# Hybrid layer: state-space mixer, attention, cross attention, and routed mixture of experts

A Trainium2 kernel in raw Bass, and a series of changes to it. Each change is traced through the code, then its result is given.

The kernel runs one program per engine and orders them with explicit semaphores. After the mixer, attention and cross attention, the tokens and their gates are stored to `tg`, and 64 experts are worked through in passes of 128 slots each, passes after the first only if `needs_pass` finds an expert with more tokens. In a pass the pool engine copies an index column into `ixb`, gathers token rows into `xg`, and scatters finished rows from `yo`; the tensor engine transposes the rows and does the gate, up and down matmuls. The scalar and vector engines empty PSUM, form the hidden rows and apply the gates. Counts on `xg_ld`, `e_xtr`, `e_gc`, `e_y`, `e_yea`, `e_yev`, `y_out` and `s_pool` tie these steps together.

## The inputs

The reference program's inputs, by name, type and shape:

~~~text
x: float32 [1, 512, 1024]
mem: float32 [1, 256, 1024]
positions: int32 [1, 512]
g_mix: float32 [1, 1024]
w_in: float32 [1, 1024, 2048]
a_re: float32 [1, 32, 64]
a_im: float32 [1, 32, 64]
log_dt: float32 [1, 32]
b_re: float32 [1, 32, 64, 16]
b_im: float32 [1, 32, 64, 16]
c_re: float32 [1, 32, 16, 64]
c_im: float32 [1, 32, 16, 64]
d_skip: float32 [1, 512]
w_glu: float32 [1, 512, 512]
g_ssm_out: float32 [1, 512]
lam_q1: float32 [1, 64]
lam_k1: float32 [1, 64]
lam_q2: float32 [1, 64]
lam_k2: float32 [1, 64]
g_sub: float32 [1, 128]
w_out: float32 [1, 1024, 1024]
g_x: float32 [1, 1024]
g_mem: float32 [1, 1024]
wq_x: float32 [1, 1024, 1024]
wk_x: float32 [1, 1024, 1024]
wv_x: float32 [1, 1024, 1024]
wo_x: float32 [1, 1024, 1024]
g_ffn: float32 [1, 1024]
w_router: float32 [1, 1024, 64]
router_bias: float32 [1, 64]
w_gate: float32 [1, 64, 1024, 256]
w_up: float32 [1, 64, 1024, 256]
w_down: float32 [1, 64, 256, 1024]
ws_gate: float32 [1, 1024, 256]
ws_up: float32 [1, 1024, 256]
ws_down: float32 [1, 256, 1024]
g_final: float32 [1024]
~~~

## The kernel

This version passes the check below. Parts that the changes do not touch are left out, as marked.

~~~python
import math
from contextlib import ExitStack
import numpy as np
import concourse.bass as bass
from concourse import mybir
ALU = mybir.AluOpType
ACT = mybir.ActivationFunctionType
AX = mybir.AxisListType
F32 = mybir.dt.float32
I32 = mybir.dt.int32
U32 = mybir.dt.uint32
P = 128
D = 1024
S = 512
NT = S // P
NC_D = D // P
SW = 512
G, GC, NS = 32, 16, 64
NPR = G // 2
CH = 8
NCH = S // CH
HEADS, DQ = 4, 64
MEM = 256
NE, TOPK, NG, KG = 64, 8, 8, 4
PER = NE // NG
DE = 256
SLOTS = P
PASSES = S // SLOTS
EPS = 1e-6
LAMBDA0 = 0.8 - 0.6 * math.exp(0.0)
BIG = 1e30
GELU_C = math.sqrt(2.0 / math.pi)
TWO_PI = 2.0 * math.pi
# ... lines 34 to 36 left out
ROUND = 12582912.0
PI_MAX = 3.1415925
C_ID, C_ONE, C_CAUSAL, C_FREQ, C_SLOT, C_BEFORE = 0, 128, 192, 320, 352, 356
NCONST = 420
def shape_constants():
    c = np.zeros((P, NCONST), np.float32)
    c[:, C_ID:C_ID + P] = np.eye(P)
    c[:, C_ONE:C_ONE + NE] = 1.0
    q, k = np.arange(P)[:, None], np.arange(P)[None, :]
    c[:, C_CAUSAL:C_CAUSAL + P] = np.where(k <= q, 0.0, -BIG)
    c[:, C_FREQ:C_FREQ + DQ // 2] = 10000.0 ** (-np.arange(0, DQ, 2) / DQ)
    for i in range(NT):
        c[:, C_SLOT + i] = S * TOPK + 1 - TOPK * (P * i + np.arange(P))
    a, b = np.arange(NG)[:, None], np.arange(NG)[None, :]
    c[:, C_BEFORE:C_BEFORE + NG * NG] = (b < a).astype(np.float32).ravel()
    return c
INPUTS = ["x", "mem", "positions", "g_mix", "w_in", "a_re", "a_im", "log_dt", "b_re", "b_im", "c_re", "c_im",
# ... lines 54 to 56 left out
R_LDT, R_ARE, R_AIM, R_GMIX, R_GX, R_GMEM, R_GFFN, R_GSSM, R_GSUB, NROWS = 0, 16, 32, 48, 56, 64, 72, 80, 84, 85
def hybrid_layer(nc, t, consts, out):
    ctx = ExitStack()
    def sb(name, shape, dt=F32):
        return ctx.enter_context(nc.sbuf_tensor(name, shape, dt))
    def sem(name):
        return ctx.enter_context(nc.semaphore(name))
# ... lines 64 to 74 left out
    ps = ctx.enter_context(nc.psum_tensor("ps", [P, 8, 512], F32))
# ... lines 76 to 81 left out
    causal = cst[:, C_CAUSAL:C_CAUSAL + P]
    def view(base, off, *dims):
        n = int(np.prod(dims))
        v = base[:, off:off + n]
        names = "abcd"[:len(dims)]
        if len(dims) == 1:
            return v
        return v.rearrange("p (%s) -> p %s" % (" ".join(names), " ".join(names)),
                           **{k: d for k, d in zip(names, dims)})
    K = 256
# ... lines 92 to 132 left out
    TGW = D + NE
    tg = nc.dram_tensor("tokens_gates", (S, TGW), F32, kind="Internal").ap()
    yr = nc.dram_tensor("expert_rows", (S * TOPK, D), F32, kind="Internal").ap()
    blocks = []
    def half_blocks(name, ncb):
        w = t[name][0]
        for cb in range(ncb):
            for hf in range(2):
                src = w[hf * 512:(hf + 1) * 512, cb * 512:(cb + 1) * 512].rearrange("(c p) n -> p c n", p=P)
                blocks.append((name, cb, hf, [(lambda v: v.rearrange("p (c n) -> p c n", c=4), src)]))
# ... lines 143 to 160 left out
    for i, b in enumerate(blocks):
        run[i % 3] += 16 * len(b[3])
        dw_target.append(run[i % 3])
    dw_half = sem("dw_first_half_used")
    s_x = sem("x_loaded")
    s_cst = sem("consts_loaded")
    s_prow = sem("param_rows_loaded")
    s_ldt = sem("log_dt_loaded")
    s_ldtw = sem("log_dt_spread")
    s_par = sem("ssm_params_loaded")
    s_misc = sem("misc_loaded")
    s_dve = sem("dve_step")
    s_dvt = sem("dve_tail_step")
    s_act = sem("act_step")
    s_pool = sem("pool_step")
    s_idx = sem("index_columns_used")
    s_sq = sem("squares_ready")
    s_var = sem("variance_ready")
    s_sd = sem("deviation_ready")
    s_nrm = sem("normed_ready")
    s_tf = sem("turned_filled")
    s_tea = sem("turned_evac_act")
    s_tev = sem("turned_evac_dve")
    s_pc = sem("param_cols_filled")
    s_pce = sem("param_cols_ready")
    s_trig = sem("angles_ready")
    s_sin = sem("sines_ready")
    s_ex = sem("ssm_exp_ready")
    s_dtm = sem("ssm_rate_ready")
    s_z = sem("z_filled")
    s_zu = sem("z_uv_evac")
    s_zq = sem("z_qk_roped")
    s_un = sem("u_chunked")
    s_un2 = sem("u_regrouped")
# ... lines 195 to 267 left out
    s_vt = sem("slot_values_turned")
    s_srt = sem("slots_sorted")
    s_srf = sem("slots_turned")
    s_tab = sem("slot_tables_ready")
    s_sh = sem("shared_filled")
    s_shs = sem("shared_silu_ready")
    s_shh = sem("shared_hidden_ready")
    s_sht = sem("shared_turned")
    s_she = sem("shared_turned_evac")
    s_shd = sem("shared_down_filled")
    s_h3 = sem("h3_ready")
    ring_ld = [sem(f"expert_weights{i}") for i in range(4)]
    xg_ld = [sem(f"gathered{i}") for i in range(4)]
    y_out = [sem(f"rows_scattered{i}") for i in range(2)]
    e_xtr = sem("e_tokens_turned")
    e_xta = sem("e_tokens_evac_act")
    e_xtv = sem("e_tokens_evac_dve")
    e_gc = sem("e_gate_copied")
    e_gu = sem("e_gate_up_filled")
    e_si = sem("e_silu_ready")
    e_hid = sem("e_hidden_ready")
    e_ht = sem("e_hidden_turned")
    e_hte = sem("e_hidden_turned_evac")
    e_y = sem("e_down_filled")
    e_yea = sem("e_down_evac_act")
    e_yev = sem("e_down_evac_dve")
    s_fz = sem("gather_buffers_zeroed")
    s_rows = sem("all_rows_scattered")
    s_yl = [sem(f"rows_loaded{i}") for i in range(3)]
# ... lines 297 to 303 left out
    for name, cb, hf, _ in blocks:
        if hf == 0 and (name, cb, 1) in index:
            firsts += 1
            release.append((dw_half, firsts))
        else:
            s_done, n = done_of[name]
            ends[s_done.name] = ends.get(s_done.name, 0) + n
            release.append((s_done, ends[s_done.name]))
    tp = view(z, 0, NT, D)
    scr = view(z, 16 * K, 12, NT * NE)
    grow = view(ya, 0, D)
    rbias = view(ya, D, NE)
    wr = view(ya, D + NE, NC_D, NE)
    gw = view(scr[:, 0, :], 0, NT, NE)
    tv = view(z, 28 * K, S)
    ts_ = view(z, 30 * K, SLOTS)
    tabs = sb("tabs", [P, 2, NE], U32)
    ixb = sb("ixb", [P, 6], U32)
    gcb = sb("gcb", [P, 4])
    sha = view(tok, 0, NT, DE)
    shat = view(tok, D, 2, S)
    xg = [act_t[:, b * TGW:(b + 1) * TGW] for b in range(3)] + [tok[:, 0:TGW]]
    hid = [tok[:, TGW + b * DE:TGW + (b + 1) * DE] for b in range(2)]
    slu = [tok[:, TGW + (2 + b) * DE:TGW + (3 + b) * DE] for b in range(2)]
    htt = [view(tok, TGW + (4 + b) * DE, 2, P) for b in range(2)]
    xtt = [view(z, b * 4 * K, NC_D, P) for b in range(2)]
    yo = [view(z, (8 + b * 4) * K, D) for b in range(2)]
    def ring_wgu(j):
        return ring[:, j, 0:4096].rearrange("p (u c n) -> p u c n", u=2, c=NC_D)
    def ring_wd(j):
        return ring[:, j, 4096:6144].rearrange("p (c n) -> p c n", c=2)
    block = ctx.enter_context(nc.Block())
    def needs_pass(eng, p):
        return eng.If(eng.value_load(ti[0:1, 0:1], min_val=0, max_val=S) > SLOTS * p)
    def scattered(e, j):
        if isinstance(e, int):
            return 16 * (e // 2)
        return (e - j) * 8 + 16 * (j // 2)
    def gathered(e, j):
        if isinstance(e, int):
            return 16 * (e // 4) + 16
        return (e - j) * 4 + 16
    def load_expert(sp, e, j):
        for u, name in enumerate(("w_gate", "w_up")):
            sp.dma_start(ring_wgu(j)[:, u], t[name][0][e].rearrange("(p c) n -> p c n", c=NC_D)
                         ).then_inc(ring_ld[j], 16)
        sp.dma_start(ring_wd(j), t["w_down"][0][e].rearrange("(p c) n -> p c n", c=2)).then_inc(ring_ld[j], 16)
    @block.sync
    def _(sp):
        sp.dma_start(cst[:], consts).then_inc(s_cst, 16)
        for i in range(NT):
            sp.dma_start(h[:, i, :], t["x"][0, i * P:(i + 1) * P, :]).then_inc(s_x, 16)
        for r, name, n in ((R_ARE, "a_re", 16), (R_AIM, "a_im", 16)):
            sp.dma_start(prow[r:r + n, :], t[name][0].rearrange("(k a) p -> k (a p)", a=2)).then_inc(s_prow, 16)
# ... lines 358 to 361 left out
        def load_block(i):
            if i >= 3:
                sp.wait_ge(*release[i - 3])
            for place, src in blocks[i][3]:
                sp.dma_start(place(dw[:, i % 3, :]), src).then_inc(dw_loaded[i % 3], 16)
# ... lines 367 to 378 left out
        sp.dma_start(ti[:, 0:NT], t["positions"].rearrange("b (i p) -> p (b i)", p=P),
                     allow_slow_non_contiguous=True).then_inc(s_misc, 16)
        for n, name in enumerate(("lam_q1", "lam_k1", "lam_q2", "lam_k2")):
            sp.dma_start(rsc[:, n * DQ:(n + 1) * DQ],
# ... lines 383 to 385 left out
        for i in range(NT):
            sp.wait_ge(s_zu, i + 1)
            if i == 0:
                sp.wait_ge(s_tf, NC_D)
            sp.dma_start(un[i * 16:(i + 1) * 16, :, :], z3[:, i, 0:SW]).then_inc(s_un, 16)
        sp.wait_ge(s_ke, 8)
        for s in range(1, CH):
# ... lines 393 to 396 left out
        for i in range(NT):
            sp.dma_start(y3[:, i, :], un[i * 16:(i + 1) * 16, :, :]).then_inc(s_yt, 16)
        sp.dma_start(dsk, t["d_skip"].to_broadcast([P, SW])).then_inc(s_yt, 16)
        for m in range(2):
            sp.dma_start(memn[:, m, :], t["mem"][0, m * P:(m + 1) * P, :]).then_inc(s_mem, 16)
# ... lines 402 to 412 left out
        for i in range(NT):
            sp.wait_ge(s_tp, i + 1)
            sp.dma_start(tg[i * P:(i + 1) * P, 0:D], tp[:, i, :]).then_inc(s_tg, 16)
        sp.wait_ge(s_gw, 1)
        sp.dma_start(tg.rearrange("(i p) n -> p i n", p=P)[:, :, D:TGW], gw).then_inc(s_tg, 16)
        load_expert(sp, 3, 3)
        with sp.Fori(0, NE // 4 - 1) as it:
            for j in range(4):
                sp.wait_ge(e_y, it * 4 + (j + 1))
                load_expert(sp, it * 4 + (4 + j), j)
        sp.wait_ge(s_cnti, 1)
        for p in range(1, PASSES):
            with needs_pass(sp, p):
                with sp.Fori(0, NE // 4) as it:
                    for j in range(4):
                        sp.wait_ge(e_y, it * 4 + (NE * p - 3 + j))
                        load_expert(sp, it * 4 + j, j)
        sp.wait_ge(s_rows, 1)
# ... lines 431 to 443 left out
    def _(pe):
        def turn(done, n_tok=NT, src=None, dst_waits=()):
            for c in range(NC_D):
                for i in range(n_tok):
                    if c == 0:
                        for s, v in dst_waits[i]:
                            pe.wait_ge(s, v)
                    ins = pe.transpose(ps[:, c, i * P:(i + 1) * P], src[:, i, c * P:(c + 1) * P], ident)
                ins.then_inc(done, 1)
        def dense(keys, bank0, nj, lhs, rhs, done, m=P, n=512, bank_waits=()):
            for q, key in enumerate(keys):
# ... lines 455 to 458 left out
                for j in range(nj):
                    if q == 0 and j < len(bank_waits):
                        for s, v in bank_waits[j]:
                            pe.wait_ge(s, v)
# ... lines 463 to 469 left out
        def w4(w):
            return w.rearrange("p (c n) -> p c n", c=4)
        def tokens_lhs(w, c, c4, j):
            return at3[:, c, j * P:(j + 1) * P]
        def weight_rhs(w, c, c4, j):
            return w4(w)[:, c4, :]
        pe.wait_ge(s_cst, 16)
        pe.wait_ge(s_prow, 16 * 8)
        pe.wait_ge(s_ldtw, 1)
        pe.transpose(ps[:, 7, 0:NROWS], prow[0:NROWS, :], ident[0:NROWS, 0:NROWS]).then_inc(s_pc, 1)
        pe.wait_ge(s_par, 16 * 12)
        for ri in range(2):
# ... lines 482 to 488 left out
        for cb in range(4):
# ... lines 490 to 495 left out
            else:
                waits = [[(s_zq, i + 1)] for i in range(NT)]
            dense([("w_in", cb, 0), ("w_in", cb, 1)], 4 * (cb % 2), NT, tokens_lhs, weight_rhs, s_z,
                  bank_waits=waits)
        pe.wait_ge(s_bbar, 1)
        pe.wait_ge(s_cab, 8)
        for k in range(NPR):
            if k == 0:
                pe.wait_ge(s_zq, 8)
            if k == 8:
                pe.wait_ge(s_zu, 8)
# ... lines 507 to 567 left out
        def scores(u):
            i, hd = divmod(u, HEADS)
            if u >= 2:
                pe.wait_ge(s_e, 2 * (u - 1))
            for m in range(2):
                rows = slice(m * DQ, (m + 1) * DQ)
                ins = pe.matmul(ps[:, 2 * (u % 2) + m, 0:(i + 1) * P], qt[rows, hd, i * P:(i + 1) * P],
                                kt[rows, hd, 0:(i + 1) * P], start=True, stop=True)
            ins.then_inc(s_sc, 1)
# ... lines 577 to 593 left out
        NU = NT * HEADS
# ... lines 595 to 641 left out
        def cross_scores(i):
            if i >= 2:
                pe.wait_ge(s_ce, 4 * (i - 1))
            for hd in range(4):
                for c in range(2):
                    ins = pe.matmul(ps[:, 2 * (i % 2) + hd // 2, (hd % 2) * MEM:(hd % 2 + 1) * MEM],
                                    qx[:, 2 * hd + c, i * P:(i + 1) * P], kx[:, 2 * hd + c, :],
                                    start=(c == 0), stop=(c == 1))
            ins.then_inc(s_cs, 1)
# ... lines 651 to 701 left out
        for cb in range(2):
            if cb == 1:
                pe.wait_ge(s_srt, 1)
                pe.wait_ge(s_cnti, 1)
                pe.transpose(ps[:, 0, 0:NE], ts_[0:NE, :], ident[0:NE, 0:NE]).then_inc(s_srf, 1)
            for i in range(NT):
                if cb == 1:
# ... lines 709 to 714 left out
        def down(j, waits):
            for s, v in waits:
                pe.wait_ge(s, v)
            for n in range(2):
                for c in range(2):
                    ins = pe.matmul(ps[:, 5 + n, :], htt[j % 2][:, c, :], ring_wd(j)[:, c, n * 512:(n + 1) * 512],
                                    start=(c == 0), stop=(c == 1))
            ins.then_inc(e_y, 1)
        def expert(e, j, it, first=False, last=False):
            pe.wait_ge(ring_ld[j], it * 48 + 48)
            pe.wait_ge(e_xta, e + 1)
            pe.wait_ge(e_xtv, e + 1)
            for c in range(NC_D):
                ins = pe.matmul(ps[:, 2 + j % 2, :], xtt[j % 2][:, c, :], ring_wgu(j)[:, :, c, :],
                                start=(c == 0), stop=(c == NC_D - 1))
            ins.then_inc(e_gu, 1)
            if not last:
                pe.wait_ge(xg_ld[(j + 1) % 4], it * 16 + 16 * (1 + (j + 1) // 4))
                for c in range(NC_D):
                    ins = pe.transpose(ps[:, c // 4, (c % 4) * P:(c % 4 + 1) * P],
                                       xg[(j + 1) % 4][:, c:D:NC_D], ident)
                ins.then_inc(e_xtr, 1)
            if not first:
                pe.wait_ge(e_hte, e)
                if not (isinstance(e, int) and e == 1):
                    pe.wait_ge(e_yea, e - 1)
                    pe.wait_ge(e_yev, e - 1)
                down((j - 1) % 4, ())
            pe.wait_ge(e_hid, e + 1)
            for c in range(2):
                ins = pe.transpose(ps[:, 4, c * P:(c + 1) * P], hid[j % 2][:, c:DE:2], ident)
            ins.then_inc(e_ht, 1)
        def one_pass(p):
            base, itb = NE * p, NE // 4 * p
            pe.wait_ge(xg_ld[0], 16 * (NE // 4 * p + 1))
            if p == 0:
                pe.wait_ge(s_shh, NT)
            for c in range(NC_D):
                ins = pe.transpose(ps[:, c // 4, (c % 4) * P:(c % 4 + 1) * P], xg[0][:, c:D:NC_D], ident)
            ins.then_inc(e_xtr, 1)
            for j in range(4):
                expert(base + j, j, itb, first=(j == 0))
            with pe.Fori(1, NE // 4 - 1) as it:
                for j in range(4):
                    expert(it * 4 + (base + j), j, it + itb)
            for j in range(4):
                expert(base + NE - 4 + j, j, itb + NE // 4 - 1, last=(j == 3))
            down(3, [(e_hte, base + NE), (e_yea, base + NE - 1), (e_yev, base + NE - 1)])
        pe.wait_ge(s_tab, 1)
        pe.wait_ge(s_h3, 2 * NT)
        one_pass(0)
        for p in range(1, PASSES):
            with needs_pass(pe, p):
                pe.wait_ge(s_srt, p + 1)
                pe.transpose(ps[:, 0, 0:NE], ts_[0:NE, :], ident[0:NE, 0:NE]).then_inc(s_srf, 1)
                pe.wait_ge(s_tab, p + 1)
                one_pass(p)
    @block.scalar
    def _(act):
        steps = [0]
        def link(ins):
            steps[0] += 1
            ins.then_inc(s_act, 1)
            act.wait_ge(s_act, steps[0])
        def squares(base, n_tile, src, junk, width, waits):
            for i in range(n_tile):
                for s, v in waits[i]:
                    act.wait_ge(s, v)
                act.activation(junk[:, i, 0:width], src[:, i, 0:width], ACT.Square, accum_out=st[:, base + i:base + i + 1]
                               ).then_inc(s_sq, 1)
        def roots(n, a, b):
            act.wait_ge(s_var, n)
            act.activation(st[:, b], st[:, a], ACT.Sqrt).then_inc(s_sd, 1)
        def turned(first, gain, n_tok, dst):
            for c in range(0, NC_D, 2):
                act.wait_ge(s_tf, first + c + 1)
                if gain is None:
                    act.activation(dst[:, c, :], ps[:, c, 0:n_tok], ACT.Copy).then_inc(s_tea, 1)
                else:
                    act.activation(dst[:, c, :], ps[:, c, 0:n_tok], ACT.Copy, scale=gain[:, c:c + 1]).then_inc(s_tea, 1)
# ... lines 795 to 816 left out
        for i in range(NT):
            act.wait_ge(s_z, i + 1)
            act.activation(z3[:, i, 0:SW], ps[:, i, :], ACT.Copy).then_inc(s_zu, 1)
        act.wait_ge(s_zero, 2)
        for ri in range(2):
# ... lines 822 to 829 left out
        for i in range(NT):
            act.wait_ge(s_z, 12 + i + 1)
            act.activation(z3[:, i, 3 * SW:4 * SW], ps[:, 4 + i, :], ACT.Copy).then_inc(s_zu, 1)
        act.wait_ge(s_zero, 3)
        for b in range(8):
# ... lines 835 to 860 left out
        for u in range(NT * HEADS):
# ... lines 862 to 872 left out
            if hd == HEADS - 1:
                act.wait_ge(s_o, i + 1)
                act.wait_ge(s_yt, 16 * (NT + 1))
                act.activation(tok3[:, i, SW:D], ps[:, 6 + i % 2, :], ACT.Copy).then_inc(s_oe, 1)
        act.wait_ge(s_oe, NT)
        for i in range(NT):
# ... lines 879 to 931 left out
        for i in range(NT):
            act.wait_ge(s_sh, i + 1)
            if i == 0:
                act.wait_ge(s_tf, 40)
                act.wait_ge(s_tp, NT)
            act.activation(sha[:, i, :], ps[:, 4 + i, 0:DE], ACT.Silu).then_inc(s_shs, 1)
        act.wait_ge(s_sht, 1)
        act.activation(shat[:, 0, :], ps[:, 2, :], ACT.Copy).then_inc(s_she, 1)
        def expert(e, j, first=False, last=False):
            act.wait_ge(e_gu, e + 1)
            act.activation(slu[j % 2], ps[:, 2 + j % 2, 0:DE], ACT.Silu).then_inc(e_si, 1)
            if not last:
                act.wait_ge(e_xtr, e + 2)
                act.activation(xtt[(j + 1) % 2][:, 0:4, :], ps[:, 0, :].rearrange("p (c n) -> p c n", c=4), ACT.Copy
                               ).then_inc(e_xta, 1)
            if not first:
                down_out(e - 1, (j - 1) % 4)
        def down_out(e, j):
            act.wait_ge(e_y, e + 1)
            if not (isinstance(e, int) and e < 2):
                act.wait_ge(y_out[j % 2], scattered(e, j))
            act.activation(yo[j % 2][:, 0:512], ps[:, 5, :], ACT.Copy).then_inc(e_yea, 1)
        def one_pass(p):
            base = NE * p
            act.wait_ge(e_xtr, base + 1)
            act.activation(xtt[0][:, 0:4, :], ps[:, 0, :].rearrange("p (c n) -> p c n", c=4), ACT.Copy
                           ).then_inc(e_xta, 1)
            for j in range(4):
                expert(base + j, j, first=(j == 0))
            with act.Fori(1, NE // 4 - 1) as it:
                for j in range(4):
                    expert(it * 4 + (base + j), j)
            for j in range(4):
                expert(base + NE - 4 + j, j, last=(j == 3))
            down_out(base + NE - 1, 3)
        act.wait_ge(s_tg, 16 * (NT + 1))
        act.wait_ge(s_cnti, 1)
        one_pass(0)
        for p in range(1, PASSES):
            with needs_pass(act, p):
                one_pass(p)
        for i in range(NT):
            act.wait_ge(s_red, i + 1)
            act.activation(tok3[:, i, :], h[:, i, :], ACT.Square, accum_out=st[:, i:i + 1]).then_inc(s_sq, 1)
            roots(7 + i, slice(i, i + 1), slice(8 + i, 9 + i))
    @block.vector
    def _(dve):
        steps, chain = [0], [s_dve]
        def link(ins):
            steps[0] += 1
            ins.then_inc(chain[0], 1)
            dve.wait_ge(chain[0], steps[0])
        def mul(o, a, b):
            return dve.tensor_tensor(o, a, b, ALU.mult)
        def add(o, a, b):
            return dve.tensor_tensor(o, a, b, ALU.add)
        def sub(o, a, b):
            return dve.tensor_tensor(o, a, b, ALU.subtract)
        def rstd(n, var, width, dev, r):
            link(dve.tensor_scalar(var, var, 1.0 / width, EPS, ALU.mult, ALU.add))
            dve.sem_inc(s_var, 1)
            dve.wait_ge(s_sd, n)
            q = st2[:, 40:40 + r.shape[1]]
            link(dve.reciprocal(r, dev))
            link(mul(q, r, r))
            link(mul(q, q, var))
            link(dve.tensor_scalar(q, q, -0.5, 1.5, ALU.mult, ALU.add))
            link(mul(r, r, q))
        def reduce_angle(x, k, rs, rc):
            link(dve.tensor_scalar(k, x, 1.0 / TWO_PI, ROUND, ALU.mult, ALU.add))
            link(dve.tensor_scalar(k, k, ROUND, None, ALU.subtract))
            link(dve.scalar_tensor_tensor(out=rs, in0=k, scalar=-PI_1, in1=x, op0=ALU.mult, op1=ALU.add))
            link(dve.scalar_tensor_tensor(out=rs, in0=k, scalar=-PI_2, in1=rs, op0=ALU.mult, op1=ALU.add))
            link(dve.scalar_tensor_tensor(out=rs, in0=k, scalar=-PI_3, in1=rs, op0=ALU.mult, op1=ALU.add))
            link(dve.tensor_scalar(rs, rs, PI_MAX, -PI_MAX, ALU.min, ALU.max))
            link(dve.scalar_tensor_tensor(out=rc, in0=rs, scalar=-1.0, in1=rs, op0=ALU.mult, op1=ALU.max))
            return dve.tensor_scalar(rc, rc, -1.0, math.pi / 2, ALU.mult, ALU.add)
        def cmul(o, a, b, s4):
            mul(s4[0], a[0], b[0])
            mul(s4[1], a[1], b[1])
            mul(s4[2], a[0], b[1])
            link(mul(s4[3], a[1], b[0]))
            sub(o[0], s4[0], s4[1])
            link(add(o[1], s4[2], s4[3]))
        def normed(src, r):
            for i in range(NT):
                dve.tensor_scalar(tok3[:, i, :], src[:, i, :], r[:, i:i + 1], None, ALU.mult).then_inc(s_nrm, 1)
        def turned(first, gain, n_tok, dst):
            for c in range(1, NC_D, 2):
                dve.wait_ge(s_tf, first + c + 1)
                dve.tensor_scalar(dst[:, c, :], ps[:, c, 0:n_tok], gain[:, c:c + 1], None, ALU.mult).then_inc(s_tev, 1)
        dve.wait_ge(s_ldt, 16)
        dve.tensor_copy(prow[R_LDT:R_LDT + 16, :].rearrange("k (a p) -> k a p", a=2),
# ... lines 1025 to 1044 left out
        flat = csn[:].rearrange("p t i f -> p t (i f)")
        reduce_angle(flat[:, 0], rsc[:, 0:P], flat[:, 1], flat[:, 0]).then_inc(s_trig, 1)
        dve.wait_ge(s_ex, 3)
        link(sub(st[:, 42:43], st[:, 41:42], st[:, 40:41]))
# ... lines 1049 to 1102 left out
        link(mul(k4(ab[0]), up[1], cc[1]))
        sub(t1, t1, ab[0]).then_inc(s_ca, 1)
        dve.wait_ge(s_ca, 1)
        mul(k4(ab[1]), up[1], cc[0])
        link(mul(k4(ab[0]), up[0], cc[1]))
        dve.scalar_tensor_tensor(out=ab[1], in0=ab[1], scalar=-1.0, in1=ab[0], op0=ALU.mult, op1=ALU.subtract
                                 ).then_inc(s_ca, 1)
        def rope(cb):
            for i in range(NT):
                dve.wait_ge(s_z, 4 * cb + i + 1)
                x = ps[:, 4 * (cb % 2) + i, :].rearrange("p (m h f) -> p m h f", m=8, h=2)
                o = z3[:, i, cb * SW:(cb + 1) * SW].rearrange("p (m h f) -> p m h f", m=8, h=2)
                r = rsc.rearrange("p (m h f) -> p m h f", m=8, h=2)
                cos = csn[:, 0, i, :].unsqueeze(1).to_broadcast([P, 8, 32])
                sin = csn[:, 1, i, :].unsqueeze(1).to_broadcast([P, 8, 32])
                for a in range(2):
                    mul(o[:, :, a, :], x[:, :, a, :], cos)
                if cb > 1 or i:
                    dve.wait_ge(s_zq, 4 * (cb - 1) + i)
                dve.scalar_tensor_tensor(out=r[:, :, 0, :], in0=x[:, :, 1, :], scalar=-1.0, in1=sin,
                                         op0=ALU.mult, op1=ALU.mult)
                link(mul(r[:, :, 1, :], x[:, :, 0, :], sin))
                add(z3[:, i, cb * SW:(cb + 1) * SW], z3[:, i, cb * SW:(cb + 1) * SW], rsc).then_inc(s_zq, 1)
        dve.wait_ge(s_sin, 4)
        rope(1)
        dve.wait_ge(s_cab, 8)
        mul(k4(ab[0]), dn[0], bb[0])
        link(mul(k4(t1), dn[1], bb[1]))
        link(sub(ab[0], ab[0], t1))
        mul(k4(ab[1]), dn[0], bb[1])
        link(mul(k4(t1), dn[1], bb[0]))
        add(ab[1], ab[1], t1).then_inc(s_ab, 1)
        dve.wait_ge(s_ab, 1)
        rope(2)
        e8 = [smt[8], smt[9]]
# ... lines 1138 to 1200 left out
        def row_max(u):
            i = u // HEADS
            n = (i + 1) * P
            sc = ps[:, 2 * (u % 2):2 * (u % 2) + 2, 0:n]
            mx = st[:, 44 + 2 * (u % 2):46 + 2 * (u % 2)]
            dve.wait_ge(s_sc, u + 1)
            link(add(sc[:, :, i * P:n], sc[:, :, i * P:n], causal.unsqueeze(1).to_broadcast([P, 2, P])))
            link(dve.tensor_reduce(mx, sc, AX.X, ALU.max))
            dve.tensor_scalar(mx, mx, -(DQ ** -0.5), None, ALU.mult).then_inc(s_mx, 1)
        def weights(u):
            i = u // HEADS
# ... lines 1212 to 1252 left out
        for i in range(NT):
            dve.tensor_scalar(tok3[:, i, 0:SW], gl[2][:, i, :], st2[:, i:i + 1], None, ALU.mult).then_inc(s_cat, 1)
        dve.wait_ge(s_sq, 10)
        rstd(4, st[:, 4:6], D, st[:, 12:14], st2[:, 0:2])
        for m in range(2):
            dve.tensor_scalar(memn[:, m, :], memn[:, m, :], st2[:, m:m + 1], None, ALU.mult).then_inc(s_memn, 1)
        turned(8, pcol[:, R_GMEM:R_GMEM + 8], MEM, memt)
        for q in range(4):
# ... lines 1261 to 1265 left out
        turned(16, gcat, S, at3)
        def residual(filled, ready, first=0, bank=lambda n: n):
            for n in range(first, first + 8):
                cb, i = divmod(n, NT)
                hh = h[:, i, cb * 512:(cb + 1) * 512]
                dve.wait_ge(filled, n + 1)
                add(hh, hh, ps[:, bank(n), :]).then_inc(ready, 1)
# ... lines 1273 to 1280 left out
        def cross_max(i):
            mx = st[:, 16 + 4 * (i % 2):20 + 4 * (i % 2)]
            dve.wait_ge(s_cs, i + 1)
            link(dve.tensor_reduce(mx, ps[:, 2 * (i % 2):2 * (i % 2) + 2, :].rearrange("p b (h n) -> p (b h) n", h=2),
                                   AX.X, ALU.max))
            dve.tensor_scalar(mx, mx, -(256 ** -0.5), None, ALU.mult).then_inc(s_cm, 1)
        cross_max(0)
        for i in range(NT):
# ... lines 1289 to 1347 left out
        link(mul(r3[9], r3[9], st2[:, 4:8].unsqueeze(2).to_broadcast([P, NT, NE])))
        dve.tensor_scalar(r[0], r[9], 2.5, None, ALU.mult).then_inc(s_gw, 1)
        for i in range(NT):
            dve.wait_ge(s_shs, i + 1)
            mul(sha[:, i, :], sha[:, i, :], ps[:, 4 + i, DE:2 * DE]).then_inc(s_shh, 1)
        dve.wait_ge(s_cntf, 1)
        link(dve.tensor_reduce(st2[0:NE, 60:61], ps[0:NE, 0, 0:NE], AX.X, ALU.max))
        dve.tensor_copy(ti[0:NE, 0:1], st2[0:NE, 60:61]).then_inc(s_cnti, 1)
        def slot_table():
            for q in range(SLOTS // 8):
                link(dve.max(out=ts_[0:NE, 8 * q:8 * q + 8], in_=tv[0:NE, :]))
                ins = dve.match_replace(out=tv[0:NE, :], in_to_replace=ts_[0:NE, 8 * q:8 * q + 8],
                                        in_values=tv[0:NE, :], imm_value=0.0)
                if q < SLOTS // 8 - 1:
                    link(ins)
            ins.then_inc(s_srt, 1)
        def addresses(p):
            dve.wait_ge(s_srf, p + 1)
            link(dve.tensor_scalar(r[10][:, 0:NE], ps[:, 0, 0:NE], -1.0, float(S * TOPK), ALU.mult, ALU.add))
            link(dve.tensor_copy(tabs[:, 1, :], r[10][:, 0:NE]))
            dve.tensor_scalar(tabs[:, 0, :], tabs[:, 1, :], 3, None, ALU.logical_shift_right).then_inc(s_tab, 1)
        dve.wait_ge(s_vt, 1)
        link(dve.tensor_copy(tv[0:NE, :], ps[0:NE, 1, :]))
# ... lines 1371 to 1376 left out
                addresses(0)
            hh = h[:, i, cb * 512:(cb + 1) * 512]
            dve.wait_ge(s_shd, n + 1)
            add(hh, hh, ps[:, 4 + i, :]).then_inc(s_h3, 1)
        def down_out(e, j):
            dve.wait_ge(e_y, e + 1)
            if not (isinstance(e, int) and e < 2):
                dve.wait_ge(y_out[j % 2], scattered(e, j))
            dve.tensor_copy(yo[j % 2][:, 512:D], ps[:, 6, :]).then_inc(e_yev, 1)
        def slots_out(e, j, col):
            dve.wait_ge(e_xtr, e + 1)
            dve.tensor_copy(xtt[j % 2][:, 4:8, :], ps[:, 1, :].rearrange("p (c n) -> p c n", c=4)).then_inc(e_xtv, 1)
            dve.wait_ge(xg_ld[j], gathered(e, j))
            dve.tensor_copy(gcb[:, j:j + 1], xg[j][:, col:col + 1] if isinstance(col, int)
                            else xg[j][:, bass.ds(col, 1)]).then_inc(e_gc, 1)
        def expert(e, j, col, first=False, last=False):
            dve.wait_ge(e_si, e + 1)
            dve.wait_ge(e_gc, e + 1)
            dve.scalar_tensor_tensor(out=hid[j % 2], in0=slu[j % 2], scalar=gcb[:, j:j + 1],
                                     in1=ps[:, 2 + j % 2, DE:2 * DE], op0=ALU.mult, op1=ALU.mult).then_inc(e_hid, 1)
            if not last:
                slots_out(e + 1, (j + 1) % 4, col + 1)
            if not first:
                down_out(e - 1, (j - 1) % 4)
            dve.wait_ge(e_ht, e + 1)
            dve.tensor_copy(htt[j % 2], ps[:, 4, 0:DE].rearrange("p (c n) -> p c n", c=2)).then_inc(e_hte, 1)
        def one_pass(p):
            base = NE * p
            slots_out(base, 0, D)
            for j in range(4):
                expert(base + j, j, D + j, first=(j == 0))
            with dve.Fori(1, NE // 4 - 1) as it:
                for j in range(4):
                    expert(it * 4 + (base + j), j, it * 4 + (D + j))
            for j in range(4):
                expert(base + NE - 4 + j, j, D + NE - 4 + j, last=(j == 3))
            down_out(base + NE - 1, 3)
        one_pass(0)
        for p in range(1, PASSES):
            with needs_pass(dve, p):
                slot_table()
                addresses(p)
                one_pass(p)
        steps[0], chain[0] = 0, s_dvt
        gf = view(z, 0, D)
        rsum = view(z, D, D)
        dve.wait_ge(s_gf, 16)
        for i in range(NT):
            dve.wait_ge(s_yl[i % 3], 16 * (i // 3 + 1))
            link(dve.tensor_reduce(rsum, ringf[:, (i % 3) * 8192:(i % 3 + 1) * 8192].rearrange("p (k d) -> p d k", k=TOPK),
                                   AX.X, ALU.add))
            add(h[:, i, :], h[:, i, :], rsum).then_inc(s_red, 1)
            dve.wait_ge(s_sq, 18 + i + 1)
            rstd(7 + i, st[:, i:i + 1], D, st[:, 8 + i:9 + i], st2[:, i:i + 1])
            dve.scalar_tensor_tensor(out=h[:, i, :], in0=h[:, i, :], scalar=st2[:, i:i + 1], in1=gf,
                                     op0=ALU.mult, op1=ALU.mult).then_inc(s_fin, 1)
    @block.gpsimd
    def _(pool):
        for ri in range(2):
            pool.memset(cab[ri], 0.0).then_inc(s_zero, 1)
        pool.memset(toep, 0.0).then_inc(s_zero, 1)
        last_token, last_row = pool.to_reg(S - 1), pool.to_reg(S * TOPK - 1)
        def index_of(b, which, col, n):
            pool.tensor_copy(ixb[:, b:b + 1], tabs[:, which, col:col + 1] if isinstance(col, int)
                             else tabs[:, which, bass.ds(col, 1)]).then_inc(s_pool, 1)
            pool.wait_ge(s_pool, n)
            pool.sem_inc(s_idx, 1)
        def gather(j, col, n):
            index_of(j, 0, col, n)
            pool.indirect_dma_start(xg[j], None, tg, bass.IndirectOffsetOnAxis(ap=ixb[:, j:j + 1], axis=0),
                                    bounds_check=last_token, oob_is_err=False).then_inc(xg_ld[j], 16)
        def expert(e, j, col, tail=False):
            if not tail:
                pool.wait_ge(e_xtr, e + 1)
                pool.wait_ge(e_gc, e + 1)
                gather(j, col + 4, e * 2 + 5)
            pool.wait_ge(e_yea, e + 1)
            pool.wait_ge(e_yev, e + 1)
            index_of(4 + j % 2, 1, col, e * 2 + (5 - j if tail else 6))
            pool.indirect_dma_start(yr, bass.IndirectOffsetOnAxis(ap=ixb[:, 4 + j % 2:5 + j % 2], axis=0), yo[j % 2],
                                    None, bounds_check=last_row, oob_is_err=False).then_inc(y_out[j % 2], 16)
        def one_pass(p):
            base = NE * p
            if p:
                pool.wait_ge(e_xtr, base)
                pool.wait_ge(e_gc, base)
            for b in range(4):
                gather(b, b, 2 * base + 1 + b)
            for j in range(4):
                expert(base + j, j, j)
            with pool.Fori(1, NE // 4 - 1) as it:
                for j in range(4):
                    expert(it * 4 + (base + j), j, it * 4 + j)
            for j in range(4):
                expert(base + NE - 4 + j, j, NE - 4 + j, tail=True)
            for b in range(2):
                pool.wait_ge(y_out[b], 16 * (NE // 2) * (p + 1))
        pool.wait_ge(s_shd, 8)
        for b in range(4):
            pool.memset(xg[b], 0.0).then_inc(s_fz, 1)
        pool.wait_ge(s_fz, 4)
        pool.wait_ge(s_tg, 16 * (NT + 1))
        pool.wait_ge(s_tab, 1)
        pool.wait_ge(s_cnti, 1)
        one_pass(0)
        for p in range(1, PASSES):
            with needs_pass(pool, p):
                pool.wait_ge(s_tab, p + 1)
                one_pass(p)
        pool.sem_inc(s_rows, 1)
    ctx.close()
def kernel(**inputs):
    import concourse.bacc as bacc
    from concourse.bass_utils import run_bass_kernel_spmd
    nc = bacc.Bacc("TRN2", target_bir_lowering=False, num_devices=1)
    arrays, tensors = {}, {}
    for name in INPUTS:
        a = np.ascontiguousarray(inputs[name])
        arrays[f"in_{name}"] = a
        tensors[name] = nc.dram_tensor(f"in_{name}", a.shape, mybir.dt.from_np(a.dtype), kind="ExternalInput").ap()
    arrays["in_consts"] = shape_constants()
    consts = nc.dram_tensor("in_consts", (P, NCONST), F32, kind="ExternalInput").ap()
    out = nc.dram_tensor("out_0", (1, S, D), F32, kind="ExternalOutput").ap()
# ... lines 1500 to 1503 left out
~~~

## The check

Each version is built for the chip and then run in the instruction-level simulator with its race detector on. The run must end, and the outputs must be finite and agree with the reference within bounds. A version can fail by a data race (a PSUM bank conflict among them), a semaphore race, a deadlock, NaN or inf, wrong values, a read of memory that it has not written, or a refusal by the build. The simulator fills memory that was never written with NaN and refuses most reads of bytes that still belong to an earlier tile.

## Change 1, to the kernel above

~~~diff
--- before.py
+++ after.py
@@ -277,7 +277,7 @@
     s_shd = sem("shared_down_filled")
     s_h3 = sem("h3_ready")
     ring_ld = [sem(f"expert_weights{i}") for i in range(4)]
-    xg_ld = [sem(f"gathered{i}") for i in range(4)]
+    xg_ld = [sem(f"gathered{i}") for i in range(2)]
     y_out = [sem(f"rows_scattered{i}") for i in range(2)]
     e_xtr = sem("e_tokens_turned")
     e_xta = sem("e_tokens_evac_act")
@@ -318,14 +318,14 @@
     tv = view(z, 28 * K, S)
     ts_ = view(z, 30 * K, SLOTS)
     tabs = sb("tabs", [P, 2, NE], U32)
-    ixb = sb("ixb", [P, 6], U32)
+    ixb = sb("ixb", [P, 4], U32)
     gcb = sb("gcb", [P, 4])
     sha = view(tok, 0, NT, DE)
     shat = view(tok, D, 2, S)
-    xg = [act_t[:, b * TGW:(b + 1) * TGW] for b in range(3)] + [tok[:, 0:TGW]]
-    hid = [tok[:, TGW + b * DE:TGW + (b + 1) * DE] for b in range(2)]
-    slu = [tok[:, TGW + (2 + b) * DE:TGW + (3 + b) * DE] for b in range(2)]
-    htt = [view(tok, TGW + (4 + b) * DE, 2, P) for b in range(2)]
+    xg = [tok[:, b * TGW:(b + 1) * TGW] for b in range(2)]
+    hid = [tok[:, 2 * TGW + b * DE:2 * TGW + (b + 1) * DE] for b in range(2)]
+    slu = [tok[:, 2 * TGW + (2 + b) * DE:2 * TGW + (3 + b) * DE] for b in range(2)]
+    htt = [view(tok, 2 * TGW + (4 + b) * DE, 2, P) for b in range(2)]
     xtt = [view(z, b * 4 * K, NC_D, P) for b in range(2)]
     yo = [view(z, (8 + b * 4) * K, D) for b in range(2)]
     def ring_wgu(j):
@@ -341,8 +341,8 @@
         return (e - j) * 8 + 16 * (j // 2)
     def gathered(e, j):
         if isinstance(e, int):
-            return 16 * (e // 4) + 16
-        return (e - j) * 4 + 16
+            return 16 * (e // 2) + 16
+        return (e - j) * 8 + (16 * (j // 2) + 16)
     def load_expert(sp, e, j):
         for u, name in enumerate(("w_gate", "w_up")):
             sp.dma_start(ring_wgu(j)[:, u], t[name][0][e].rearrange("(p c) n -> p c n", c=NC_D)
@@ -729,10 +729,10 @@
                                 start=(c == 0), stop=(c == NC_D - 1))
             ins.then_inc(e_gu, 1)
             if not last:
-                pe.wait_ge(xg_ld[(j + 1) % 4], it * 16 + 16 * (1 + (j + 1) // 4))
+                pe.wait_ge(xg_ld[(j + 1) % 2], it * 32 + (16 * ((j + 1) // 2) + 16))
                 for c in range(NC_D):
                     ins = pe.transpose(ps[:, c // 4, (c % 4) * P:(c % 4 + 1) * P],
-                                       xg[(j + 1) % 4][:, c:D:NC_D], ident)
+                                       xg[(j + 1) % 2][:, c:D:NC_D], ident)
                 ins.then_inc(e_xtr, 1)
             if not first:
                 pe.wait_ge(e_hte, e)
@@ -746,7 +746,7 @@
             ins.then_inc(e_ht, 1)
         def one_pass(p):
             base, itb = NE * p, NE // 4 * p
-            pe.wait_ge(xg_ld[0], 16 * (NE // 4 * p + 1))
+            pe.wait_ge(xg_ld[0], 16 * (32 * p + 1))
             if p == 0:
                 pe.wait_ge(s_shh, NT)
             for c in range(NC_D):
@@ -1386,9 +1386,9 @@
         def slots_out(e, j, col):
             dve.wait_ge(e_xtr, e + 1)
             dve.tensor_copy(xtt[j % 2][:, 4:8, :], ps[:, 1, :].rearrange("p (c n) -> p c n", c=4)).then_inc(e_xtv, 1)
-            dve.wait_ge(xg_ld[j], gathered(e, j))
-            dve.tensor_copy(gcb[:, j:j + 1], xg[j][:, col:col + 1] if isinstance(col, int)
-                            else xg[j][:, bass.ds(col, 1)]).then_inc(e_gc, 1)
+            dve.wait_ge(xg_ld[j % 2], gathered(e, j))
+            dve.tensor_copy(gcb[:, j:j + 1], xg[j % 2][:, col:col + 1] if isinstance(col, int)
+                            else xg[j % 2][:, bass.ds(col, 1)]).then_inc(e_gc, 1)
         def expert(e, j, col, first=False, last=False):
             dve.wait_ge(e_si, e + 1)
             dve.wait_ge(e_gc, e + 1)
@@ -1436,45 +1436,45 @@
             pool.memset(cab[ri], 0.0).then_inc(s_zero, 1)
         pool.memset(toep, 0.0).then_inc(s_zero, 1)
         last_token, last_row = pool.to_reg(S - 1), pool.to_reg(S * TOPK - 1)
+        def gather(e, j):
+            pool.indirect_dma_start(xg[j % 2], None, tg, bass.IndirectOffsetOnAxis(ap=ixb[:, j % 2:j % 2 + 1], axis=0),
+                                    bounds_check=last_token, oob_is_err=False).then_inc(xg_ld[j % 2], 16)
         def index_of(b, which, col, n):
             pool.tensor_copy(ixb[:, b:b + 1], tabs[:, which, col:col + 1] if isinstance(col, int)
                              else tabs[:, which, bass.ds(col, 1)]).then_inc(s_pool, 1)
             pool.wait_ge(s_pool, n)
-            pool.sem_inc(s_idx, 1)
-        def gather(j, col, n):
-            index_of(j, 0, col, n)
-            pool.indirect_dma_start(xg[j], None, tg, bass.IndirectOffsetOnAxis(ap=ixb[:, j:j + 1], axis=0),
-                                    bounds_check=last_token, oob_is_err=False).then_inc(xg_ld[j], 16)
-        def expert(e, j, col, tail=False):
-            if not tail:
+        def expert(e, j, col, left=2):
+            if left == 2:
                 pool.wait_ge(e_xtr, e + 1)
                 pool.wait_ge(e_gc, e + 1)
-                gather(j, col + 4, e * 2 + 5)
+                index_of(j % 2, 0, col + 2, e * 2 + 3)
+                gather(e + 2, j + 2)
             pool.wait_ge(e_yea, e + 1)
             pool.wait_ge(e_yev, e + 1)
-            index_of(4 + j % 2, 1, col, e * 2 + (5 - j if tail else 6))
-            pool.indirect_dma_start(yr, bass.IndirectOffsetOnAxis(ap=ixb[:, 4 + j % 2:5 + j % 2], axis=0), yo[j % 2],
+            index_of(2 + j % 2, 1, col, e * 2 + 2 + left)
+            pool.indirect_dma_start(yr, bass.IndirectOffsetOnAxis(ap=ixb[:, 2 + j % 2:3 + j % 2], axis=0), yo[j % 2],
                                     None, bounds_check=last_row, oob_is_err=False).then_inc(y_out[j % 2], 16)
         def one_pass(p):
             base = NE * p
             if p:
                 pool.wait_ge(e_xtr, base)
                 pool.wait_ge(e_gc, base)
-            for b in range(4):
-                gather(b, b, 2 * base + 1 + b)
+            for b in range(2):
+                index_of(b, 0, b, 2 * base + 1 + b)
+                gather(base + b, b)
             for j in range(4):
                 expert(base + j, j, j)
             with pool.Fori(1, NE // 4 - 1) as it:
                 for j in range(4):
                     expert(it * 4 + (base + j), j, it * 4 + j)
             for j in range(4):
-                expert(base + NE - 4 + j, j, NE - 4 + j, tail=True)
+                expert(base + NE - 4 + j, j, NE - 4 + j, left=min(2, 3 - j))
             for b in range(2):
                 pool.wait_ge(y_out[b], 16 * (NE // 2) * (p + 1))
         pool.wait_ge(s_shd, 8)
-        for b in range(4):
+        for b in range(2):
             pool.memset(xg[b], 0.0).then_inc(s_fz, 1)
-        pool.wait_ge(s_fz, 4)
+        pool.wait_ge(s_fz, 2)
         pool.wait_ge(s_tg, 16 * (NT + 1))
         pool.wait_ge(s_tab, 1)
         pool.wait_ge(s_cnti, 1)
~~~

The change cuts the gather buffers xg and semaphores xg_ld from four to two, moves xg into tok and the expert scratch within it, shrinks ixb to four columns, and drops the s_idx increment. Two things are to be checked: whether each gather into xg[j % 2] starts only after the buffer's previous readers have finished, and whether every xg_ld and s_pool wait value equals the count issued by then.

The gather of expert e + 2 fills `xg[j % 2]`, the buffer of expert e. Its readers are the eight transposes, the last raising `e_xtr` to e + 1, and the copy into `gcb`, raising `e_gc` to e + 1. The pool's `expert` waits for both counts before `gather(e + 2, j + 2)`. The scatter of e - 1 in front of it needs a down projection from the tensor engine's expert e, while gather e + 2 is first awaited in expert e + 1, so no circle forms. The first writes, the memsets, follow `pool.wait_ge(s_shd, 8)`, when the shared expert's matmuls are over.

Expert e owns gather number e // 2 + 1 on its semaphore. `it * 32 + (16 * ((j + 1) // 2) + 16)` and `gathered` both yield 16 times that number, and 32 gathers per pass give `16 * (32 * p + 1)`.

`s_pool` gains 2 from the opening gathers, then reaches 2e + 3 and 2e + 4 per expert. In the first pass experts 62 and 63 make one copy each and await 127 and 128, the exact counts.

Verdict: it passes the check.

Result: the version passed the check.

## Change 2, on top of change 1

This one passes the check and is taken as given; a later change starts from it.

~~~diff
--- before.py
+++ after.py
@@ -173,7 +173,6 @@
     s_dvt = sem("dve_tail_step")
     s_act = sem("act_step")
     s_pool = sem("pool_step")
-    s_idx = sem("index_columns_used")
     s_sq = sem("squares_ready")
     s_var = sem("variance_ready")
     s_sd = sem("deviation_ready")
~~~

## Change 3, on top of change 1

~~~diff
--- before.py
+++ after.py
@@ -322,10 +322,10 @@
     gcb = sb("gcb", [P, 4])
     sha = view(tok, 0, NT, DE)
     shat = view(tok, D, 2, S)
-    xg = [tok[:, b * TGW:(b + 1) * TGW] for b in range(2)]
-    hid = [tok[:, 2 * TGW + b * DE:2 * TGW + (b + 1) * DE] for b in range(2)]
-    slu = [tok[:, 2 * TGW + (2 + b) * DE:2 * TGW + (3 + b) * DE] for b in range(2)]
-    htt = [view(tok, 2 * TGW + (4 + b) * DE, 2, P) for b in range(2)]
+    xg = [act_t[:, b * TGW:(b + 1) * TGW] for b in range(3)] + [tok[:, 0:TGW]]
+    hid = [tok[:, TGW + b * DE:TGW + (b + 1) * DE] for b in range(2)]
+    slu = [tok[:, TGW + (2 + b) * DE:TGW + (3 + b) * DE] for b in range(2)]
+    htt = [view(tok, TGW + (4 + b) * DE, 2, P) for b in range(2)]
     xtt = [view(z, b * 4 * K, NC_D, P) for b in range(2)]
     yo = [view(z, (8 + b * 4) * K, D) for b in range(2)]
     def ring_wgu(j):
@@ -341,8 +341,8 @@
         return (e - j) * 8 + 16 * (j // 2)
     def gathered(e, j):
         if isinstance(e, int):
-            return 16 * (e // 2) + 16
-        return (e - j) * 8 + (16 * (j // 2) + 16)
+            return 16 * (e // 4) + 16
+        return (e - j) * 4 + 16
     def load_expert(sp, e, j):
         for u, name in enumerate(("w_gate", "w_up")):
             sp.dma_start(ring_wgu(j)[:, u], t[name][0][e].rearrange("(p c) n -> p c n", c=NC_D)
@@ -1443,6 +1443,7 @@
             pool.tensor_copy(ixb[:, b:b + 1], tabs[:, which, col:col + 1] if isinstance(col, int)
                              else tabs[:, which, bass.ds(col, 1)]).then_inc(s_pool, 1)
             pool.wait_ge(s_pool, n)
+            pool.sem_inc(s_idx, 1)
         def expert(e, j, col, left=2):
             if left == 2:
                 pool.wait_ge(e_xtr, e + 1)
~~~

The change restores the four-entry xg list with its tok offsets for hid, slu and htt, restores the divide-by-four counts in gathered, and increments s_idx in index_of. Two things are to be checked: whether slots_out copies each gate into gcb only after that expert's gather has landed, and whether the bytes now under xg, hid, slu and htt have no earlier reader left when first written.

`slots_out(e, j, col)` first runs `dve.wait_ge(e_xtr, e + 1)`. The transposes behind that count follow the tensor engine's own wait on `xg_ld` for 16 · (e // 2 + 1), the full count of expert e's gather. The new value, 16 · (e // 4) + 16, never exceeds it and so cannot block. The gate copy therefore follows its gather, and the next gather into that buffer waits for `e_gc` at e + 1.

Memset, gather and transpose index `xg` with 0 and 1 only, so both buffers are `act_t` columns 0 to 2175. Their first writes stand behind `pool.wait_ge(s_shd, 8)`. Those eight groups close the shared expert; MATMULs complete in program order, and the groups depend on `sha` and `shat`, which the scalar and vector engines make after their earlier work. The kernel above puts `xg[0]` and `xg[1]` in the same columns behind the same wait.

`hid`, `slu` and `htt` take `tok` columns 1088 to 2623, over the end of `shat` at 2047. The first write is the Silu into `slu` after `e_gu`, whose matmuls come after the shared ones in the tensor engine's program. The bytes are free.

Verdict: it passes the check.

Result: the version passed the check.

## Change 4, to the kernel above

~~~diff
--- before.py
+++ after.py
@@ -729,10 +729,10 @@
                                 start=(c == 0), stop=(c == NC_D - 1))
             ins.then_inc(e_gu, 1)
             if not last:
-                pe.wait_ge(xg_ld[(j + 1) % 4], it * 16 + 16 * (1 + (j + 1) // 4))
+                pe.wait_ge(xg_ld[(j + 1) % 2], it * 32 + (16 * ((j + 1) // 2) + 16))
                 for c in range(NC_D):
                     ins = pe.transpose(ps[:, c // 4, (c % 4) * P:(c % 4 + 1) * P],
-                                       xg[(j + 1) % 4][:, c:D:NC_D], ident)
+                                       xg[(j + 1) % 2][:, c:D:NC_D], ident)
                 ins.then_inc(e_xtr, 1)
             if not first:
                 pe.wait_ge(e_hte, e)
~~~

The change makes the tensor engine's expert wait on xg_ld[(j + 1) % 2] with counts of 32 per round and transpose from xg[(j + 1) % 2]. Two things are to be checked: whether gather raises that xg_ld entry to each awaited value without needing later tensor-engine work, and whether the xg buffer transposed is the one into which expert e + 1 was gathered.

The pool's gather of expert e raises `xg_ld[e % 4]`, so `xg_ld[0]` is raised by experts 0, 4, 8 and so on. In the first group the tensor engine now awaits `xg_ld[1]` at 16, `xg_ld[0]` at 32, `xg_ld[1]` at 32, and at j = 3 `xg_ld[0]` at 48. Experts 0 and 4 supply 32. The missing 16 belong to expert 8, whose gather is issued in the pool's expert 4.

The pool cannot get that far: its expert 2 waits for `e_yea` at 3. That evacuation is in the scalar engine's expert 3, behind `e_xtr` at 5 and the down projection of expert 2. The tensor engine issues both the fifth set of transposes and that down projection after its wait for 48, with `e_xtr` at 4. Tensor waits for pool, pool for scalar, scalar for tensor.

The buffer is wrong too: at j = 1, `xg[0]` holds expert 4's rows, while expert 2 was gathered into `xg[2]`. Values are compared only once the program ends, so the circle is met first.

Verdict: it deadlocks.

Result: the version deadlocked.

~~~text
DeadlockException: Deadlock detected!
simulate(): machine quiescent with 24 timeline(s) still parked — deadlock:
  core 0 I-2056: parked on DeviceAcquire { device: Engine { engine: PE, component: WAIT_STAGE }, role: OTHER, parts: DeviceParts { mask: 65535, mode: 0 } }
  core 0 I-2056: parked on SemWait { wait: SyncWait { sync_type: semaphore, id: 222, ant_name: Some("gathered0"), wait_mode: sem_ge_imm, wait_value: Some(48), wait_reg: None }, receive_overhead_ns: 29 }
  core 0 I-2057: parked on DeviceAcquire { device: Engine { engine: PE, component: WAIT_STAGE }, role: OTHER, parts: DeviceParts { mask: 65535, mode: 0 } }
  core 0 I-2058: parked on DeviceAcquire { device: Engine { engine: PE, component: WAIT_STAGE }, role: OTHER, parts: DeviceParts { mask: 65535, mode: 0 } }
[cut]
~~~

## Change 5, on top of change 2

~~~diff
--- before.py
+++ after.py
@@ -170,7 +170,6 @@
     s_par = sem("ssm_params_loaded")
     s_misc = sem("misc_loaded")
     s_dve = sem("dve_step")
-    s_dvt = sem("dve_tail_step")
     s_act = sem("act_step")
     s_pool = sem("pool_step")
     s_sq = sem("squares_ready")
@@ -975,11 +974,11 @@
             roots(7 + i, slice(i, i + 1), slice(8 + i, 9 + i))
     @block.vector
     def _(dve):
-        steps, chain = [0], [s_dve]
+        steps = [0]
         def link(ins):
             steps[0] += 1
-            ins.then_inc(chain[0], 1)
-            dve.wait_ge(chain[0], steps[0])
+            ins.then_inc(s_dve, 1)
+            dve.wait_ge(s_dve, steps[0])
         def mul(o, a, b):
             return dve.tensor_tensor(o, a, b, ALU.mult)
         def add(o, a, b):
@@ -1116,12 +1115,10 @@
                 sin = csn[:, 1, i, :].unsqueeze(1).to_broadcast([P, 8, 32])
                 for a in range(2):
                     mul(o[:, :, a, :], x[:, :, a, :], cos)
-                if cb > 1 or i:
-                    dve.wait_ge(s_zq, 4 * (cb - 1) + i)
-                dve.scalar_tensor_tensor(out=r[:, :, 0, :], in0=x[:, :, 1, :], scalar=-1.0, in1=sin,
-                                         op0=ALU.mult, op1=ALU.mult)
+                mul(r[:, :, 0, :], x[:, :, 1, :], sin)
                 link(mul(r[:, :, 1, :], x[:, :, 0, :], sin))
-                add(z3[:, i, cb * SW:(cb + 1) * SW], z3[:, i, cb * SW:(cb + 1) * SW], rsc).then_inc(s_zq, 1)
+                sub(o[:, :, 0, :], o[:, :, 0, :], r[:, :, 0, :])
+                add(o[:, :, 1, :], o[:, :, 1, :], r[:, :, 1, :]).then_inc(s_zq, 1)
         dve.wait_ge(s_sin, 4)
         rope(1)
         dve.wait_ge(s_cab, 8)
@@ -1416,7 +1413,6 @@
                 slot_table()
                 addresses(p)
                 one_pass(p)
-        steps[0], chain[0] = 0, s_dvt
         gf = view(z, 0, D)
         rsum = view(z, D, D)
         dve.wait_ge(s_gf, 16)
@@ -1434,40 +1430,38 @@
         for ri in range(2):
             pool.memset(cab[ri], 0.0).then_inc(s_zero, 1)
         pool.memset(toep, 0.0).then_inc(s_zero, 1)
-        last_token, last_row = pool.to_reg(S - 1), pool.to_reg(S * TOPK - 1)
         def gather(e, j):
             pool.indirect_dma_start(xg[j % 2], None, tg, bass.IndirectOffsetOnAxis(ap=ixb[:, j % 2:j % 2 + 1], axis=0),
-                                    bounds_check=last_token, oob_is_err=False).then_inc(xg_ld[j % 2], 16)
+                                    bounds_check=S - 1, oob_is_err=False).then_inc(xg_ld[j % 2], 16)
         def index_of(b, which, col, n):
             pool.tensor_copy(ixb[:, b:b + 1], tabs[:, which, col:col + 1] if isinstance(col, int)
                              else tabs[:, which, bass.ds(col, 1)]).then_inc(s_pool, 1)
             pool.wait_ge(s_pool, n)
-        def expert(e, j, col, left=2):
-            if left == 2:
-                pool.wait_ge(e_xtr, e + 1)
-                pool.wait_ge(e_gc, e + 1)
-                index_of(j % 2, 0, col + 2, e * 2 + 3)
-                gather(e + 2, j + 2)
+        def expert(e, j, col, first=False, last=False):
+            if not last:
+                if not (isinstance(e, int) and e == 0):
+                    pool.wait_ge(e_xtr, e)
+                    pool.wait_ge(e_gc, e)
+                index_of((j + 1) % 2, 0, col + 1, e * 2 + 2)
+                gather(e + 1, j + 1)
             pool.wait_ge(e_yea, e + 1)
             pool.wait_ge(e_yev, e + 1)
-            index_of(2 + j % 2, 1, col, e * 2 + 2 + left)
+            index_of(2 + j % 2, 1, col, e * 2 + (2 if last else 3))
             pool.indirect_dma_start(yr, bass.IndirectOffsetOnAxis(ap=ixb[:, 2 + j % 2:3 + j % 2], axis=0), yo[j % 2],
-                                    None, bounds_check=last_row, oob_is_err=False).then_inc(y_out[j % 2], 16)
+                                    None, bounds_check=S * TOPK - 1, oob_is_err=False).then_inc(y_out[j % 2], 16)
         def one_pass(p):
             base = NE * p
             if p:
-                pool.wait_ge(e_xtr, base)
                 pool.wait_ge(e_gc, base)
-            for b in range(2):
-                index_of(b, 0, b, 2 * base + 1 + b)
-                gather(base + b, b)
+            index_of(0, 0, 0, 2 * base + 1)
+            gather(base, 0)
             for j in range(4):
-                expert(base + j, j, j)
+                expert(base + j, j, j, first=(j == 0))
             with pool.Fori(1, NE // 4 - 1) as it:
                 for j in range(4):
                     expert(it * 4 + (base + j), j, it * 4 + j)
             for j in range(4):
-                expert(base + NE - 4 + j, j, NE - 4 + j, left=min(2, 3 - j))
+                expert(base + NE - 4 + j, j, NE - 4 + j, last=(j == 3))
             for b in range(2):
                 pool.wait_ge(y_out[b], 16 * (NE // 2) * (p + 1))
         pool.wait_ge(s_shd, 8)
~~~

The change gathers one expert ahead instead of two, keeps vector links on s_dve throughout, rewrites rope's rotation without its s_zq waits, and passes integer bounds to the indirect DMAs. Two things are to be checked: whether the pool's expert can issue each gather without waiting for tensor-engine work that follows that gather, and whether the tail's s_dve counts are reached whichever needs_pass blocks run.

The pool's `expert(e)` issues gather e + 1 behind the scatter of e - 1, which awaits `e_yea` at e. For e = 1 that is down projection 0, which the tensor engine issues in its expert 1 after waiting for gather 2: a circle. In the tail, `steps[0]` includes 31 links of `slot_table` and 2 of `addresses` per conditional pass, so each skipped pass leaves `s_dve` 33 short. Both lie far behind `rope(1)`.

There `r` is one view of `rsc` for every i. At i = 0 the vector engine links the second product, then issues `sub(o[:, :, 0, :], o[:, :, 0, :], r[:, :, 0, :])` without an increment, then the `add`. At i = 1 it waits only on `s_z`, and `mul(r[:, :, 0, :], x[:, :, 1, :], sin)` overwrites what that `sub` reads. Its last wait on its own work is the link before the `sub`; the `s_zq` wait is gone.

The Vector queue is strict FIFO and three operations stand between, but the race detector requires a wait, and this unsynchronized write comes first.

Verdict: it fails with a data race.

Result: the version failed with a data race.

~~~text
RaceCondition: Single-core race (core 0)
WRITE(ring) without proper synchronization with prior op READ(ring) which is DVE instruction #114, but this WRITE is only synchronized with DVE instructions through #113.
Prior Instruction I-4642 : DVE TensorTensor wait:S[dve_step]>=45 out=[dt.float32@z_set+512:[[8192, 128], [64, 8], [1, 32]]] in=[dt.float32@z_set+512:[[8192, 128], [64, 8], [1, 32]], dt.float32@ring_set:[[24576, 128], [64, 8], [1, 32]]] op=AluOpType.subtract 
Current Instruction I-4647 : DVE TensorTensor out=[dt.float32@ring_set:[[24576, 128], [64, 8], [1, 32]]] in=[dt.float32@ps_set+2592:[[4096, 128], [64, 8], [1, 32]], dt.float32@csn_set+160:[[256, 128], [0, 8], [1, 32]]] op=AluOpType.mult 
~~~
